# A change to a kernel

A Trainium2 kernel in raw Bass. Each change is traced through the code before it is run; then its result is given, and at the end why.

## The inputs

From the reference program:

~~~python
D_MODEL = 1024
BATCH = 1
SEQ = 2048
DEPTH = 1
D_MIX = D_MODEL
GLA_HEADS = 4
GLA_DV = 128
GLA_DK = 64
GLA_KEY = GLA_HEADS * GLA_DK
GLA_VAL = GLA_HEADS * GLA_DV
GATE_RANK = 16
GATE_TAU = 16.0
CHUNK = 64
CONV_CH = D_MIX - GLA_VAL
CONV_GROUPS = 8
CONV_W = 31
D_FF = 4 * D_MODEL
EPS = 1e-6
OFF_Q = 0
OFF_K = OFF_Q + GLA_KEY
OFF_V = OFF_K + GLA_KEY
OFF_G = OFF_V + GLA_VAL
OFF_A = OFF_G + GLA_VAL
OFF_C = OFF_A + GATE_RANK
D_IN = OFF_C + 2 * CONV_CH
kernel_name = "hybrid_gla_conformer_conv_block"
_drawn_inputs = setup_inputs
def setup_inputs(seed: int = 0) -> dict:
    key = jax.random.key(seed)
    ks = jax.random.split(key, 16)
    f32 = jnp.float32
    nrm = lambda k, shape, s: jax.random.normal(k, shape, f32) * s
    return {
        "x": jax.random.normal(ks[0], (BATCH, SEQ, D_MODEL), f32),
        "norm1_g": 1.0 + nrm(ks[1], (DEPTH, D_MODEL), 0.02),
        "w_in": nrm(ks[2], (DEPTH, D_MODEL, D_IN), D_MODEL ** -0.5),
        "w_gate_up": nrm(ks[3], (DEPTH, GATE_RANK, GLA_KEY), GATE_RANK ** -0.5),
        "b_gate": nrm(ks[4], (DEPTH, GLA_KEY), 0.1),
        "gla_norm_g": 1.0 + nrm(ks[5], (DEPTH, GLA_DV), 0.02),
        "conv_w": nrm(ks[6], (DEPTH, CONV_W, CONV_CH), CONV_W ** -0.5),
        "conv_b": nrm(ks[7], (DEPTH, CONV_CH), 0.02),
        "conv_norm_g": 1.0 + nrm(ks[8], (DEPTH, CONV_CH), 0.02),
        "conv_norm_b": nrm(ks[9], (DEPTH, CONV_CH), 0.02),
        "w_out": nrm(ks[10], (DEPTH, D_MIX, D_MODEL), D_MIX ** -0.5),
        "norm2_g": 1.0 + nrm(ks[11], (DEPTH, D_MODEL), 0.02),
        "w_mlp_in": nrm(ks[12], (DEPTH, D_MODEL, D_FF), D_MODEL ** -0.5),
        "w_mlp_out": nrm(ks[13], (DEPTH, D_FF, D_MODEL), D_FF ** -0.5),
        "final_norm_g": 1.0 + nrm(ks[14], (D_MODEL,), 0.02),
    }
def setup_inputs(seed=0):
    import zlib
    import numpy as np
    out = dict(_drawn_inputs(seed))
    spreads = {}
    factors = {'norm1_g': 2.837,
     'b_gate': 3.227,
     'gla_norm_g': 6.154,
     'conv_b': 12.181,
     'conv_norm_g': 46.253,
     'conv_norm_b': 46.171,
     'norm2_g': 9.822,
     'final_norm_g': 8.237}
    for name, (base, spread) in spreads.items():
        noise = np.random.default_rng([zlib.crc32(name.encode()), seed]).standard_normal(out[name].shape)
        drawn = base * np.exp(spread * noise) if base else spread * noise
        out[name] = __import__('jax').numpy.asarray(drawn.astype(out[name].dtype))
    for name, factor in factors.items():
        out[name] = (out[name] * factor).astype(out[name].dtype)
    return out
~~~

## The kernel

This version passes the check below. Parts that the changes do not touch are left out, as marked.

~~~python
import math
from contextlib import ExitStack
import concourse.bass as bass
from concourse import mybir
F32 = mybir.dt.float32
F32R = mybir.dt.float32r
BF16 = mybir.dt.bfloat16
I32 = mybir.dt.int32
ALU = mybir.AluOpType
ACT = mybir.ActivationFunctionType
P = 128
D_MODEL = 1024
# ... lines 13 to 16 left out
KEY = HEADS * DK
# ... lines 18 to 57 left out
NF = D_FF // FC
UP = 2 * FT
NW = NH * NF
N_PLAIN = 3
NS = NW - N_PLAIN
TURN = NF - N_PLAIN
# ... lines 64 to 66 left out
DOWN_RAW = 3
# ... lines 68 to 241 left out
def hybrid_block(nc, x, norm1_g, w_in, w_gate_up, b_gate, gla_norm_g, conv_w, conv_b, conv_norm_g,
                 conv_norm_b, w_out, norm2_g, w_mlp_in, w_mlp_out, final_norm_g, out):
    with ExitStack() as ctx:
# ... lines 245 to 327 left out
        h12 = over("res_sb", "h12", [P, 4, 512])
        h22 = over("fac", "h22", [P, 4, 512])
        h21 = over("x_nat", "h21", [P, 4, 512])
        mul_hi = {2: xT_hi[:, 0:4, :], 4: xT_hi[:, 4:8, :], 7: hT1_hi[:, 0:4, :], 5: hT1_hi[:, 4:8, :]}
        mul_lo = {2: xT_lo[:, 0:4, :], 4: xT_lo[:, 4:8, :], 7: hT1_lo[:, 0:4, :], 5: hT1_lo[:, 4:8, :]}
        mul_sum = {2: h11[:, :, :], 5: h22[:, :, :]}
# ... lines 334 to 339 left out
        mul_again_src = {2: h11[:, :, :], 3: h12[:, :, :], 7: h21[:, :, :], 5: h22[:, :, :], 1: mul_sum[1], 6: mul_sum[6],
# ... lines 341 to 351 left out
        down_hi = [over(tile, f"down_hi{i}", [P, 512 + HALF], F32R, at) for i, (tile, at) in enumerate(DOWN_AT)]
        down_lo = [over(tile, f"down_lo{i}", [P, 512 + HALF], F32R, at + 6 * KB) for i, (tile, at) in enumerate(DOWN_AT)]
# ... lines 354 to 445 left out
        pre_ok = sem("pre_ok")
# ... lines 447 to 488 left out
        def nth_sum(w, p):
            return len(F_SUMS) * w + F_SUMS.index(p) + 1
# ... lines 491 to 501 left out
        H_BLOCK = dict(h11=h11, h12=h12, h21=h21, h22=h22)
# ... lines 503 to 550 left out
        def sources(steps):
            out = []
            for step in steps:
                name = step[0]
                if name in COLUMNS + COLUMN_HALVES:
                    i = 1 if name in COLUMNS else 0
                    off = (OFF_C + CONV_CH, OFF_C, OFF_Q, OFF_G)[(COLUMNS if i else COLUMN_HALVES).index(name)] + step[1] * P
# ... lines 558 to 578 left out
        def nth_new(n):
            return FIRSTS.index(n)
# ... lines 581 to 585 left out
        def _(sp):
# ... lines 587 to 619 left out
            def v_store(k, part):
                if k in V_ON_DVE:
                    sp.wait_ge(v_lo_v, V_ON_DVE.index(k) + 1)
# ... lines 623 to 704 left out
            def down_load(d):
                p, g = down_of(d), d % NF
                at = d % DOWN_RAW
# ... lines 708 to 710 left out
                pair = down_raw[at][:, 0:D_MODEL]
                if p == 2:
                    sp.dma_start(pair[:, 512:1024], w2_t[:, FT * g, 0:512]).then_inc(d_ld[at], 16)
                elif p == 5:
                    sp.dma_start(pair[:, 512:1024], w2_t[:, FT * g + 1, 512:1024]).then_inc(d_ld[at], 16)
                elif p in (3, 4):
                    c = slice(512, 1024) if p == 3 else slice(0, 512)
                    sp.dma_start(pair.rearrange("p (a c) -> p a c", a=FT),
                                 w2_t[:, FT * g:FT * g + FT, c]).then_inc(d_ld[at], 16)
                elif p == 1:
                    for i in range(FT):
                        c = slice(i * 512, i * 512 + 512)
                        sp.dma_start(pair[:, c], w2_t[:, FT * g + i, c]).then_inc(d_ld[at], 16)
                else:
                    sp.dma_start(pair, w2_t[:, FT * g + (1 if p == 7 else 0), :]).then_inc(d_ld[at], 16)
                sp.wait_ge(f_st[p], (NF + g + 1) * 16)
                sp.dma_start(down_raw[at][:, D_MODEL:].rearrange("p (h c) -> p h c", h=NH),
                             f_kept[p - 1, g, :, :, :]).then_inc(d_ld[at], 16)
# ... lines 729 to 810 left out
        def _(pool):
# ... lines 812 to 852 left out
            def split_lo(n):
                i, slot = nth_new(n), n % SLOTS
                pool.wait_ge(w_hi_ok, i + 1)
                nc.gpsimd.tensor_tensor(w_lo[:, slot, :], w_raw[:, i % STAGES, :], w_hi[:, slot, :].bitcast(F32),
                                        ALU.subtract).then_inc(w_lo_ok, 1)
# ... lines 858 to 860 left out
            def x_rs(b, t):
                pool.wait_ge(x_ssq, b * TT + t + 1)
                nc.gpsimd.tensor_tensor(rstd[:, t:t + 1], ssq[:, t:t + 1], eps_col[:, :], ALU.add).then_inc(x_rstd, 1)
# ... lines 864 to 880 left out
            def nat_rstd(n):
                pool.wait_ge(sq_ok, n + 1)
                nc.gpsimd.tensor_tensor(m_rstd[:, n:n + 1], m_ssq[:, n:n + 1], eps_col[:, :], ALU.add).then_inc(rs_ok, 1)
                pool.wait_ge(rs_ok, 2 * n + 1)
                nc.gpsimd.tensor_tensor(m_rstd[:, n:n + 1], m_rstd[:, n:n + 1], neg_half[:, :], ALU.pow).then_inc(rs_ok, 1)
            def plain_low(w, i):
                pool.wait_ge(up_hi_ok, w * FT + i + 1)
                nc.gpsimd.tensor_tensor(blocks(up_lo[:, i, :]), raw_w[w % 2][:, :, i * P:(i + 1) * P],
                                        blocks(up_hi[:, i, :].bitcast(F32)), ALU.subtract).then_inc(up_lo_ok, 1)
            def f_sum(w, p):
                a, b, op, out = {2: (F12, F22, ALU.add, f_sum12[:, :]), 5: (F11, F21, ALU.add, f_sum5[:, :]),
                                 7: (F21, F22, ALU.subtract, f_tile[:, F21, :]), 1: (F11, F22, ALU.add, f_sum12[:, :]),
                                 6: (F12, F11, ALU.subtract, f_tile[:, F12, :])}[p]
                pool.wait_ge(f_ok[a], w + 1)
                pool.wait_ge(f_ok[b], w + 1)
                if p == 2:
                    pool.wait_ge(cum_ok, NB * PAIRS * TT)
                    wait(pool, f_st[1], w * 16)
                elif p == 1:
                    pool.wait_ge(f_st[2], (w + 1) * 16)
                elif p == 5:
                    wait(pool, f_st[5], w * 16)
                nc.gpsimd.tensor_tensor(out, f_tile[:, a, :], f_tile[:, b, :], op).then_inc(f_sum_ok, 1)
            def late_sums(w, which):
                for p in which:
                    f_sum(w, p)
            def mul_back(tile, hi, lo):
                nc.gpsimd.tensor_tensor(tile[:, :, :], hi.bitcast(F32), lo.bitcast(F32), ALU.add).then_inc(back_g, 1)
            def mul_low(m, src, nth):
                pool.wait_ge(mul_hi_ok, nth)
                nc.gpsimd.tensor_tensor(mul_lo[m], src, mul_hi[m].bitcast(F32),
                                        ALU.subtract).then_inc(mul_lo_g, 1)
            def a_low(j):
                pool.wait_ge(a_hi, j + 1)
                s, q = divmod(j, NQ)
                slot = j % RING
                src = w1_block(group(s), UP_SINGLE[q]) if q in UP_SINGLE else blocks(ring_sum[:, slot, :])
                nc.gpsimd.tensor_tensor(blocks(ring_lo[:, slot, :]), src, blocks(ring_hi[:, slot, :].bitcast(F32)),
                                        ALU.subtract).then_inc(a_lo_g, 1)
            def mul_again(m):
                mul_low(m, mul_again_src[m], len(MUL_FIRST) + MUL_AGAIN.index(m) + 1)
            def up_group(s):
                w = group(s)
                a_low(NQ * s + 3)
                late_sums(w - 1, (5, 7, 1, 6))
                if s == TURN - 1:
                    mul_again(3)
# ... lines 928 to 935 stand in the diff
                    a_low(NQ * (s + 1) + 1)
# ... lines 937 to 942 stand in the diff
                    w_low(2)
                    late_sums(w, (1, 6))
            def up_pass():
                pool.wait_ge(gn_n, NB * HEADS)
                pool.wait_ge(low_ok, (NB + 2) * LOWS)
                mul_back(h22, hT1_hi[:, 4:8, :], hT1_lo[:, 4:8, :])
                pool.wait_ge(xt_pe, (NB + 2) * 2 * TT)
                mul_back(h21, xT_hi[:, 4:8, :], xT_lo[:, 4:8, :])
# ... lines 951 to 958 stand in the diff
                f_sum(2, 2)
                for s in range(NS):
                    up_group(s)
            def w_low(d):
                slot = d % RING
                pool.wait_ge(d_hi, d + 1)
                nc.gpsimd.tensor_tensor(down_lo[slot][:, 0:512], down_raw[d % DOWN_RAW][:, 512:1024],
                                        down_hi[slot][:, 0:512].bitcast(F32), ALU.subtract).then_inc(d_lo_g, 1)
            def add_second(x, n):
                p = DOWN_PRODUCTS[x]
                row, col, op = DOWN_INTO_2[p]
                pool.wait_ge(d_copy, x * NT + n + 1)
                if p == 2:
                    pool.wait_ge(row_ld[1 + 2 * (n // TT)], 32)
                elif p == 3:
                    pool.wait_ge(d_add2, n + 1)
                elif p == 4:
                    pool.wait_ge(d_add, n + 1)
                elif p == 5:
                    pool.wait_ge(d_add, 2 * NT + n + 1)
                elif p == 1:
                    pool.wait_ge(d_add2, NT + n + 1)
                into = result(n, (row, col))
                nc.gpsimd.tensor_tensor(into, into, second[:, n, :], op).then_inc(d_add2, 1)
            def first_rstd(n):
                i = HT + n
                pool.wait_ge(sq_ok, HT + 2 * n + 1)
                nc.gpsimd.tensor_tensor(m_rstd[:, i:i + 1], m_ssq[:, i:i + 1], eps_col[:, :], ALU.add).then_inc(rs_ok, 1)
                pool.wait_ge(rs_ok, 2 * HT + 3 * n + 1)
                nc.gpsimd.tensor_tensor(m_rstd[:, i:i + 1], m_rstd[:, i:i + 1], neg_half[:, :], ALU.pow).then_inc(rs_ok, 1)
            def left_sum(n):
                i = 2 * HT + n
                pool.wait_ge(sq_ok, HT + 2 * n + 2)
                nc.gpsimd.tensor_tensor(m_rstd[:, i:i + 1], m_ssq[:, i:i + 1], eps_col[:, :], ALU.add).then_inc(rs_ok, 1)
            def last_rstd(n):
                i = 3 * HT + n
                pool.wait_ge(sq_ok, HT + 2 * NT + n + 1)
                pool.wait_ge(rs_ok, 2 * HT + 3 * n + 3)
                nc.gpsimd.tensor_tensor(m_rstd[:, i:i + 1], m_ssq[:, i:i + 1], m_rstd[:, i - HT:i - HT + 1],
                                        ALU.add).then_inc(rs_ok, 1)
                pool.wait_ge(rs_ok, 2 * HT + 3 * NT + 2 * n + 1)
                nc.gpsimd.tensor_tensor(m_rstd[:, i:i + 1], m_rstd[:, i:i + 1], neg_half[:, :], ALU.pow).then_inc(rs_ok, 1)
# ... lines 1001 to 1013 left out
            def do(step, b):
# ... lines 1015 to 1044 left out
                elif name == "cn_split" and b < NB - 1:
                    for j in pair(step):
                        pool.wait_ge(cn_part_hi, b * CT + j - 1)
                        nc.gpsimd.tensor_tensor(mix_lo[:, HEADS + j, :], y_sb[:, j, :],
                                                mix_hi[:, HEADS + j, :].bitcast(F32), ALU.subtract).then_inc(cn_part_lo, 1)
                elif name == "gn_square" and b < NB - 1:
                    for h in range(HEADS):
                        pool.wait_ge(gn_sq, 2 * (b * HEADS + h + 1))
                        nc.gpsimd.tensor_tensor(mix_lo[:, h, :], gn_r[:, h, :], mix_hi[:, h, :].bitcast(F32),
                                                ALU.subtract).then_inc(gn_sq_lo, 1)
                elif name == "cn_mean" and step[1] == 1 and b < NB - 1:
                    for j in pair(step):
                        pool.wait_ge(cn_part_hi, b * CT + j + 1)
                        nc.gpsimd.tensor_tensor(mix_lo[:, HEADS + j, :], cn_work(j),
                                                mix_hi[:, HEADS + j, :].bitcast(F32), ALU.subtract).then_inc(cn_part_lo, 1)
# ... lines 1060 to 1063 left out
                elif name == "cn_mixed":
                    for j in pair(step):
                        pool.wait_ge(cn_hi, b * CT + j + 1)
                        nc.gpsimd.tensor_tensor(mix_lo[:, HEADS + j, :], y_sb[:, j, :],
                                                mix_hi[:, HEADS + j, :].bitcast(F32), ALU.subtract).then_inc(cn_lo, 1)
                elif name == "m_split":
                    plain_low(step[1] // FT, step[1] % FT)
                elif name == "gn_mixed":
# ... lines 1072 to 1074 left out
                    for i in trailing(h, HEADS):
                        pool.wait_ge(gn_hi, b * HEADS + i + 1)
                        nc.gpsimd.tensor_tensor(mix_lo[:, i, :], o_sb[:, i, :],
                                                mix_hi[:, i, :].bitcast(F32), ALU.subtract).then_inc(gn_lo, 1)
            def v_low(k):
                pool.wait_ge(v_hi_ok, k + 1)
                nc.gpsimd.tensor_tensor(mix_lo[:, k, :], v_raw[:, k, :], mix_hi[:, k, :].bitcast(F32),
                                        ALU.subtract).then_inc(v_lo_ok, 1)
# ... lines 1083 to 1100 left out
        def _(act):
# ... lines 1102 to 1135 left out
            def nat_copy(n):
                q, t = divmod(n, TT)
                for g in range(2):
                    act.wait_ge(tr_pe, 2 * n + g + 1)
                    act.wait_ge(mul_sum_ok, len(MUL_FIRST))
                    nc.scalar.activation(((h11, h21), (h12, h22))[q][g][:, :, t * P:(t + 1) * P],
# ... lines 1142 to 1183 left out
            def mul_first(m):
                mul_split(m, MUL_FIRST.index(m) + 1, mul_sum[m])
            def mul_again(i):
                m = MUL_AGAIN[i]
                if m == 2:
                    act.wait_ge(tr_ok, 2 * HT)
                elif m == 3:
                    act.wait_ge(pre_ok, 2)
                act.wait_ge(prod_pe, NQ * (TURN - 1) + i + 1)
                mul_split(m, len(MUL_FIRST) + sum(1 for a in MUL_AGAIN[:i + 1] if a in MUL_SUM_AGAIN), mul_again_src[m])
# ... lines 1194 to 1214 left out
                    rectified(s, F22, 1, f_tile[:, F22, :])
                elif k == 4:
                    act.wait_ge(comb_ok, 6 * s + 4)
                    f_free(w, F21)
                    rectified(s, F21, 2, ps[:, UP_BANK[4], :])
                elif k == 5:
                    act.wait_ge(comb_ok, 6 * s + 5)
                    f_free(w, F12)
                    rectified(s, F12, 3, ps[:, UP_BANK[5], :])
                elif k == 6:
                    act.wait_ge(comb_ok, 6 * s + 6)
                    rectified(s, F11, 4, f_tile[:, F11, :])
            def up_pass():
                plain_rectified(1, 0)
                plain_split(2, 0)
                plain_rectified(1, 1)
                mul_first(1)
                plain_rectified(1, 2)
                plain_split(2, 1)
                plain_rectified(1, 3)
                mul_first(3)
                mul_first(6)
                mul_first(4)
                a_split(0)
                a_split(1)
                for e in range(UP):
                    plain_rectified(2, e)
                a_split(2)
                a_split(3)
                for s in range(NS):
                    for k in range(NQ):
                        j = NQ * s + k + LEAD
                        if j == LEAD:
                            pass
                        elif j < NQ * NS:
                            a_split(j)
                        else:
                            down_split(j - NQ * NS)
                        up_slot(s, k)
                        if s == 0 and k == 1:
                            mul_first(7)
                        if k == 3 and 2 <= s <= HT + 1:
# ... lines 1257 to 1264 stand in the diff
                if d < 2:
                    act.wait_ge(mul_lo_v, 8)
                    act.wait_ge(mul_lo_g, 4)
                elif d < RING:
                    act.wait_ge(prod_pe, NQ * (NS - 1) + d)
                else:
                    step_done(act, d - RING)
                nc.scalar.activation(down_hi[d % RING][:, :], down_raw[d % DOWN_RAW][:, 512:2048], ACT.Copy).then_inc(d_hi, 1)
            def second_copy(x, n):
                act.wait_ge(d_add, x * NT + n + 1)
                if x == 0:
                    act.wait_ge(prod_pe, NQ * (NS - 1) + 4)
                else:
                    act.wait_ge(d_add2, (x - 1) * NT + n + 1)
                nc.scalar.activation(second[:, n, :], ps[:, DOWN_BANK[n], :], ACT.Copy).then_inc(d_copy, 1)
            def first_square(n):
                act.wait_ge(d_add, 5 * NT + n + 1)
                act.wait_ge(sq_ok, HT + 2 * n)
                nc.scalar.activation(m_junk[:, :], row_tile(n // TT * HT + n % TT), ACT.Square, scale=D_MODEL ** -0.5,
                                     accum_out=m_ssq[:, HT + n:HT + n + 1]).then_inc(sq_ok, 1)
            def left_square(n):
                act.wait_ge(d_add2, 2 * NT + n + 1)
                act.wait_ge(sq_ok, HT + 2 * n + 1)
                nc.scalar.activation(m_junk[:, 0:512], result(n, (1, 0)), ACT.Square, scale=D_MODEL ** -0.5,
                                     accum_out=m_ssq[:, 2 * HT + n:2 * HT + n + 1]).then_inc(sq_ok, 1)
            def right_square(n):
                act.wait_ge(d_add, 6 * NT + n + 1)
                act.wait_ge(sq_ok, HT + 2 * NT + n)
                nc.scalar.activation(m_junk[:, 0:512], result(n, (1, 1)), ACT.Square, scale=D_MODEL ** -0.5,
                                     accum_out=m_ssq[:, 3 * HT + n:3 * HT + n + 1]).then_inc(sq_ok, 1)
            def left_scale(n):
                act.wait_ge(rs_ok, 2 * HT + 3 * NT + 2 * n + 2)
                act.wait_ge(gain_ok, n + 1)
                nc.scalar.activation(result(n, (1, 0)), result(n, (1, 0)), ACT.Identity,
                                     scale=m_rstd[:, 3 * HT + n:3 * HT + n + 1]).then_inc(fin_a, 1)
            def down_pass():
                for d in range(ND):
                    x, g = divmod(d, NF)
                    if d + LEAD < ND:
                        down_split(d + LEAD)
                    if g == NF - 1 and x < 5:
                        for n in range(NT):
# ... lines 1307 to 1514 left out
        def _(dve):
            dve.wait_ge(g1_ld, 16)
            def tap(m, p, i):
# ... lines 1518 to 1524 left out
                if k == 0:
                    nc.vector.tensor_scalar(bank, u_sb[:, j, 0:BLK], cw_col[:, j, 0:1], cb_col[:, j:j + 1],
                                            ALU.mult, ALU.add).then_inc(tap_ok, 1)
                else:
                    if k == TAPS - 1 and not first(m):
                        dve.wait_ge(cn_lo, m * CT - CT + j + 1)
                    nc.vector.scalar_tensor_tensor(out=y_sb[:, j, :] if k == TAPS - 1 else bank, in0=u_sb[:, j, k:k + BLK],
                                                   scalar=cw_col[:, j, k:k + 1], in1=bank,
                                                   op0=ALU.mult, op1=ALU.add).then_inc(tap_ok, 1)
            def x_nrm(b, t):
                dve.wait_ge(x_rstd, (b * TT + t + 1) * 2)
                if b == NB:
                    dve.wait_ge(g2_ld, 16)
                nc.vector.scalar_tensor_tensor(out=x_tile(b, t), in0=x_tile(b, t),
                                               scalar=rstd[:, t:t + 1], in1=g_row[:, :],
                                               op0=ALU.mult, op1=ALU.mult).then_inc(x_norm, 1)
            def first_norm():
                dve.wait_ge(x_rstd, 2)
                for half, done in ((0, x_half), (1, x_norm)):
                    c = slice(half * 512, half * 512 + 512)
                    nc.vector.scalar_tensor_tensor(out=x_tile(0, 0)[:, c], in0=x_tile(0, 0)[:, c],
                                                   scalar=rstd[:, 0:1], in1=g_row[:, c],
                                                   op0=ALU.mult, op1=ALU.mult).then_inc(done, 1)
            def v_low(k):
                dve.wait_ge(v_hi_ok, k + 1)
                nc.vector.tensor_tensor(mix_lo[:, k, :], v_raw[:, k, :], mix_hi[:, k, :].bitcast(F32),
                                        ALU.subtract).then_inc(v_lo_v, 1)
            def xt_low(b, t, halves=range(2)):
                if b > NB and t == 0:
                    dve.wait_ge(state_ok, NB * TT * HEADS)
                for g in halves:
                    dve.wait_ge(xt_hi_ok, b * 2 * TT + 2 * t + g + 1)
                    src = acc[:, x_banks(b, t)[g], :].rearrange("p (k c) -> p k c", c=P)
                    at = (slice(None), slice(g * 4, g * 4 + 4), slice(t * P, (t + 1) * P))
                    nc.vector.tensor_tensor(x_lo(b)[at], src, x_hi(b)[at].bitcast(F32), ALU.subtract).then_inc(low_ok, 1)
            def nat_normalise(n):
                dve.wait_ge(rs_ok, 2 * (n + 1))
                nc.vector.scalar_tensor_tensor(out=nat[:, :], in0=nat[:, :], scalar=m_rstd[:, n:n + 1],
                                               in1=g_row[:, :], op0=ALU.mult, op1=ALU.mult).then_inc(hn_ok, 1)
            def first_square(e):
                t, q = PLAIN_UP[0][e]
                i = 2 * t + q
                dve.wait_ge(relu_ok, e + 1)
                nc.vector.tensor_tensor(f_tile[:, i, :], f_tile[:, i, :], f_tile[:, i, :], ALU.mult).then_inc(f_ok[i], 1)
            def mul_back(tile, hi, lo):
                nc.vector.tensor_tensor(tile[:, :, :], hi.bitcast(F32), lo.bitcast(F32), ALU.add).then_inc(back_v, 1)
            def mul_add(m):
                a, b, op = MUL_SUM[m]
                nc.vector.tensor_tensor(mul_sum[m], H_BLOCK[a][:, :, :], H_BLOCK[b][:, :, :], op).then_inc(mul_sum_ok, 1)
            def mul_low(m, src, nth):
                dve.wait_ge(mul_hi_ok, nth)
                nc.vector.tensor_tensor(mul_lo[m], src, mul_hi[m].bitcast(F32),
# ... lines 1577 to 1584 stand in the diff
                else:
                    if m == 6:
                        dve.wait_ge(mul_sum_ok, len(MUL_FIRST) + 1)
# ... lines 1588 to 1597 stand in the diff
                    a, b, op = UP_SUM[q]
                    w = group(s)
                    dve.wait_ge(m_ld[w % 2], (w // 2 + 1) * 16)
                    if j < RING:
                        dve.wait_ge(up_pe, N_PLAIN * UP - (1 if j < 2 else 0))
                    else:
                        dve.wait_ge(prod_pe, j - RING + 1)
                    nc.vector.tensor_tensor(blocks(ring_sum[:, j % RING, :]), w1_block(w, a), w1_block(w, b),
                                            op).then_inc(a_sum, 1)
            def a_low(j):
                s, q = divmod(j, NQ)
                if q in LO_ON_DVE:
                    slot = j % RING
                    dve.wait_ge(a_hi, j + 1)
                    src = w1_block(group(s), UP_SINGLE[q]) if q in UP_SINGLE else blocks(ring_sum[:, slot, :])
                    nc.vector.tensor_tensor(blocks(ring_lo[:, slot, :]), src, blocks(ring_hi[:, slot, :].bitcast(F32)),
                                            ALU.subtract).then_inc(a_lo_v, 1)
            def combine(s, k):
                w = group(s)
                bank = ps[:, UP_BANK[k], :]
                done = 6 * s + k - 1
                dve.wait_ge(prod_pe, NQ * s + k + 1)
                wait(dve, comb_ok, done)
                if k == 1:
                    dve.wait_ge(copy_ok, s + 1)
                    ins = nc.vector.tensor_tensor(part_t[:, :], bank, part_v[:, :], ALU.subtract)
                elif k == 2:
                    ins = nc.vector.tensor_tensor(part_v[:, :], bank, part_t[:, :], ALU.add)
                elif k == 3:
                    dve.wait_ge(f_st[4], w * 16)
                    dve.wait_ge(f_sum_ok, nth_sum(w - 1, 1))
                    ins = nc.vector.tensor_tensor(f_tile[:, F22, :], bank, part_v[:, :], ALU.add)
                elif k == 4:
                    ins = nc.vector.tensor_tensor(part_t[:, :], bank, part_t[:, :], ALU.add)
                elif k == 5:
                    ins = nc.vector.tensor_tensor(part_t[:, :], part_t[:, :], bank, ALU.subtract)
                else:
                    dve.wait_ge(f_st[3], w * 16)
                    dve.wait_ge(f_sum_ok, nth_sum(w - 1, 6))
                    ins = nc.vector.tensor_tensor(f_tile[:, F11, :], bank, part_t[:, :], ALU.add)
                ins.then_inc(comb_ok, 1)
            def up_pass():
                dve.wait_ge(h_st, (NB * 2) * 16)
                mul_back(h11, xT_hi[:, 0:4, :], xT_lo[:, 0:4, :])
                dve.wait_ge(h_st, (NB * 2 + 1) * 16)
                dve.wait_ge(low_ok, (NB + 2) * LOWS)
                mul_back(h12, hT1_hi[:, 0:4, :], hT1_lo[:, 0:4, :])
                dve.wait_ge(w_used, LAST_UNIT)
                dve.wait_ge(back_v, 1)
                dve.wait_ge(back_g, 1)
                mul_add(1)
                dve.wait_ge(back_v, 2)
                mul_add(3)
                mul_low(1, mul_sum[1], 1)
                mul_add(6)
                mul_low(6, mul_sum[6], 3)
                dve.wait_ge(back_g, 2)
                dve.wait_ge(up_pe, N_PLAIN * UP - 2)
                mul_add(4)
                a_add(0)
                a_low(0)
                mul_low(4, mul_sum[4], 4)
                a_add(2)
                a_add(3)
                a_low(2)
                mul_add(7)
                for s in range(NS):
                    for k in range(NQ):
                        if k > 0:
                            combine(s, k)
                        j = NQ * s + k + LEAD
                        if j == LEAD:
# ... lines 1670 to 1675 stand in the diff
                            f_low(j - NQ * NS)
                        if s == 0 and k == 2:
# ... lines 1678 to 1691 stand in the diff
                    a, b, op = DOWN_W_SUM[p]
                    tile = down_raw[d % DOWN_RAW]
                    dve.wait_ge(d_ld[d % DOWN_RAW], nth_load(d))
                    nc.vector.tensor_tensor(tile[:, 512:1024], tile[:, a:a + 512], tile[:, b:b + 512], op).then_inc(d_sum, 1)
            def f_low(d):
                slot = d % RING
                dve.wait_ge(d_hi, d + 1)
                nc.vector.tensor_tensor(down_lo[slot][:, 512:], down_raw[d % DOWN_RAW][:, D_MODEL:],
                                        down_hi[slot][:, 512:].bitcast(F32), ALU.subtract).then_inc(d_lo_v, 1)
            def add_first(x, n):
                p = DOWN_PRODUCTS[x]
                dve.wait_ge(d_bank, x * NT + n + 1)
                if p == 2:
                    dve.wait_ge(row_ld[1 + 2 * (n // TT)], 32)
                elif p == 3:
                    dve.wait_ge(row_ld[2 * (n // TT)], 32)
                elif p == 5:
                    dve.wait_ge(d_add, NT + n + 1)
                elif p == 1:
                    dve.wait_ge(d_add2, 3 * NT + n + 1)
                elif p == 7:
                    dve.wait_ge(d_add, 4 * NT + n + 1)
                elif p == 6:
                    dve.wait_ge(d_add2, 4 * NT + n + 1)
                into = result(n, DOWN_INTO[p])
                nc.vector.tensor_tensor(into, ps[:, DOWN_BANK[n], :], into, ALU.add).then_inc(d_add, 1)
            def first_norm_out(n):
                i = HT + n
                tile = row_tile(n // TT * HT + n % TT)
                if n == 0:
                    dve.wait_ge(gf_ld, 16)
                dve.wait_ge(rs_ok, 2 * HT + 3 * n + 2)
                nc.vector.scalar_tensor_tensor(out=tile, in0=tile, scalar=m_rstd[:, i:i + 1], in1=gf_row[:, :],
                                               op0=ALU.mult, op1=ALU.mult).then_inc(fin_v, 1)
            def left_gain(n):
                dve.wait_ge(sq_ok, HT + 2 * n + 2)
                nc.vector.tensor_tensor(result(n, (1, 0)), result(n, (1, 0)), gf_row[:, 0:512], ALU.mult).then_inc(gain_ok, 1)
            def right_norm(n):
                i = 3 * HT + n
                dve.wait_ge(rs_ok, 2 * HT + 3 * NT + 2 * n + 2)
                nc.vector.scalar_tensor_tensor(out=result(n, (1, 1)), in0=result(n, (1, 1)), scalar=m_rstd[:, i:i + 1],
                                               in1=gf_row[:, 512:], op0=ALU.mult, op1=ALU.mult).then_inc(fin_v, 1)
            def down_pass():
# ... lines 1735 to 1750 left out
            def do(step, b):
# ... lines 1752 to 1762 left out
                elif name == "make_wz":
# ... lines 1764 to 1766 left out
                    nc.vector.tensor_tensor(wz[:, :, 1, :], wz_raw[:, :, :], wz[:, :, 0, :].bitcast(F32),
                                            ALU.subtract).then_inc(wz_ok, 1)
                    nc.vector.tensor_tensor(w_up[Z_HI_AGAIN, :], w_up_raw[Z_HI_AGAIN, :], w_up[Z_HI_AGAIN, :].bitcast(F32),
                                            ALU.subtract).then_inc(wz_ok, 1)
                elif name == "z":
                    dve.wait_ge(z_ok, 2 * (b + 1))
                    nc.vector.tensor_tensor(z_parts[Z_LO, :], acc[0:2 * RANK, 0, :], z_parts[Z_HI, :].bitcast(F32),
                                            ALU.subtract).then_inc(z_lo_ok, 1)
# ... lines 1775 to 1777 left out
                elif name == "gate":
# ... lines 1779 to 1782 left out
                    nc.vector.tensor_scalar(cum[:, j, :], acc[:, 0, :], bg_col[:, j:j + 1], 0.0,
                                            ALU.add, ALU.min).then_inc(gate_min, 1)
                elif name == "decay":
                    dve.wait_ge(gate_act, b * 4 + 4)
                    dve.wait_ge(gate_min, (b + 1) * PAIRS)
                    for j in range(PAIRS):
                        for c in range(TT):
                            t = slice(c * P, (c + 1) * P)
                            nc.vector.tensor_tensor_scan(cum[:, j, t], cum[:, j, t], log1p_t[:, j, t], 0.0,
                                                         ALU.add, ALU.subtract).then_inc(cum_ok, 1)
# ... lines 1793 to 1798 left out
                elif name == "out_done":
# ... lines 1800 to 1802 left out
                    for t in range(TT):
# ... lines 1804 to 1807 left out
                        nc.vector.tensor_tensor(rows[:, t, :], acc[:, out_bank(b, half, t), :], rows[:, t, :],
                                                ALU.add).then_inc(sum_ok, 1)
                elif name == "gla_expo":
# ... lines 1811 to 1818 left out
                    for lv, s in enumerate(LEVELS):
# ... lines 1820 to 1823 left out
                        nc.vector.tensor_tensor(f5[:, :, :, 0, :], ref, c5[:, :, :, 0, :], ALU.subtract)
                        nc.vector.tensor_tensor(f5[:, :, :, 1, :], c5[:, :, :, 1, :], ref, ALU.subtract)
                    nc.vector.tensor_tensor(fac[:, NL, :, :], cc[:, :, P - 1:P].broadcast_to([P, PAIRS, P]), cc,
                                            ALU.subtract).then_inc(expo_ok, 1)
# ... lines 1828 to 1852 left out
                elif name == "gla_out":
# ... lines 1854 to 1857 left out
                    for h in range(HEADS):
                        a, r = h // 2, slice(h % 2 * DK, h % 2 * DK + DK)
                        nc.vector.scalar_tensor_tensor(out=state[r, h, :], in0=state[r, h, :],
                                                       scalar=decay[r, c % 2, a:a + 1],
                                                       in1=acc[r, 7, KEY + a * DV:KEY + (a + 1) * DV],
                                                       op0=ALU.mult, op1=ALU.add).then_inc(state_ok, 1)
                elif name == "cn_mean":
                    for j in pair(step):
                        dve.wait_ge(cn_mean_pe, b * CT + j + 1)
                        nc.vector.tensor_tensor(y_sb[:, j, :], y_sb[:, j, :], acc[:, cn_bank(b, j), :],
                                                ALU.subtract).then_inc(cn_dev, 1)
                    for j in pair(step) if b == NB - 1 and step[1] == 1 else ():
                        dve.wait_ge(cn_part_hi, b * CT + j + 1)
                        nc.vector.tensor_tensor(mix_lo[:, HEADS + j, :], cn_work(j),
                                                mix_hi[:, HEADS + j, :].bitcast(F32), ALU.subtract).then_inc(cn_part_lo, 1)
                elif name == "cn_split" and b == NB - 1:
                    for j in pair(step):
                        dve.wait_ge(cn_part_hi, b * CT + j - 1)
                        nc.vector.tensor_tensor(mix_lo[:, HEADS + j, :], y_sb[:, j, :],
                                                mix_hi[:, HEADS + j, :].bitcast(F32), ALU.subtract).then_inc(cn_part_lo, 1)
                elif b == NB - 1 and name in ("cn_rstd", "cn_mixed") and step[1] == 1:
                    for j in pair(step):
# ... lines 1880 to 1883 left out
                        else:
                            dve.wait_ge(cn_hi, b * CT + j + 1)
                            dve.wait_ge(cn_lo, b * CT + j)
                            nc.vector.tensor_tensor(mix_lo[:, HEADS + j, :], y_sb[:, j, :],
                                                    mix_hi[:, HEADS + j, :].bitcast(F32), ALU.subtract).then_inc(cn_lo, 1)
# ... lines 1889 to 1910 left out
        def _(pe):
# ... lines 1912 to 1983 left out
            def product(s, q):
                j, m = NQ * s + q, UP_PRODUCTS[q]
                pe.wait_ge(*((a_lo_g, upto(j, LO_ON_POOL)) if q in LO_ON_POOL else (a_lo_v, upto(j, LO_ON_DVE))))
                if s in (0, TURN):
# ... lines 1988 to 2065 left out
            def do(step, b):
# ... lines 2067 to 2073 left out
                elif name == "conv_gate_a":
                    m, j = b + 1, step[1]
                    if j == 0:
# ... lines 2077 to 2079 left out
                        elif not first(b):
                            pe.wait_ge(sum_ok, b * LOWS - TT + 1 + OUT_BANK[1].index(CONV_BANK[0]))
# ... lines 2082 to 2084 left out
                elif name == "conv_in_a":
# ... lines 2086 to 2090 left out
                    elif not first(b):
                        pe.wait_ge(sum_ok, b * LOWS - TT + 1 + OUT_BANK[1].index(CONV_BANK[1]))
# ... lines 2093 to 2210 left out
                elif name == "gla_scores":
# ... lines 2212 to 2223 left out
                    for i in range(2):
                        lv = 2 * part + i
                        for a in range(PAIRS):
                            if lv < NL:
                                at = i * KEY + a * P
                                ins = nc.tensor.matmul(acc[:, S_BANK, at:at + P], ke[:, lv, a, :],
# ... lines 2230 to 2277 left out
            def v_parts(k):
                if k in V_ON_DVE:
                    pe.wait_ge(v_lo_v, V_ON_DVE.index(k) + 1)
# ... lines 2281 to 2301 left out
            v_part(0, range(6, 8))
            v_part(1, range(6, 8))
            pe.wait_ge(low_ok, 5)
            v_part(2, range(0, 4))
            pe.wait_ge(low_ok, 6)
            x_tr(0, 3)
            v_part(2, range(4, 8))
            pe.wait_ge(low_ok, 8)
            v_part(3, range(0, 8))
            run(do)
            up_pass()
            down_pass()
CONSTS = 16 * (1 + Z_ROWS // RANK + 4 + 1)
V_ON_DVE = (2, 3, 5, )
WARM_UPS = 22
MADE_IDENT = 4
MADE_PLAIN = MADE_IDENT + 8
MADE = 17 + P // CONV_GROUP + 1 + 2 * NL
QK_BANK = [1, 1, 1, 0]
FIRST_QK_BANK = [1, 4, 5, 0]
G_BANK = [4, 5, 4, 5]
X_BANKS = [(0, 1), (4, 5), (0, 1), (4, 5)]
OUT_BANK = [(0, 1, 4, 5), (0, 1, 4, 5)]
CONV_BANK = (0, 1)
Y_BANK = (3, 6)
S_BANK = 2
LAST_OUT_BANK = [(2, 7, 3, 6), (4, 5, 0, 1)]
FIRST_UP = [(0, 0), (1, 0), (0, 1), (1, 1)]
FIRST_UP_BANK = (0, 1, 4, 5)
UP_PRODUCTS = (2, 3, 1, 6, 4, 5, 7)
UP_SUM = {0: ((1, 0), (1, 1), ALU.add), 2: ((0, 0), (1, 1), ALU.add), 3: ((1, 0), (0, 0), ALU.subtract),
          5: ((0, 0), (0, 1), ALU.add), 6: ((0, 1), (1, 1), ALU.subtract)}
UP_SINGLE = {1: (0, 0), 4: (1, 1)}
UP_BANK = (2, 3, 6, 7, 2, 3, 6)
LO_ON_POOL = (1, 3, 6)
LO_ON_DVE = (0, 2, 4, 5)
PLAIN_UP = [[(0, 0), (1, 0), (0, 1), (1, 1)], [(0, 0), (0, 1), (1, 0), (1, 1)], [(0, 0), (1, 0), (0, 1), (1, 1)]]
PLAIN_UP_BANK = [(0, 1, 4, 5), (2, 3, 6, 7), (0, 1, 4, 5)]
F11, F12, F21, F22 = range(4)
F_SUMS = (2, 5, 7, 1, 6)
TR_BANKS = [(0, 1), (4, 5)]
MUL_SUM = {1: ("h11", "h22", ALU.add), 3: ("h12", "h22", ALU.subtract), 6: ("h11", "h12", ALU.add),
           4: ("h21", "h11", ALU.subtract), 7: ("h21", "h22", ALU.add)}
# ... lines 2345 to 2350 stand in the diff
ROWS_ORDER = (1, 3, 0, 2)
DOWN_BANK = (0, 1, 4, 5, 7, 2, 3, 6)
DOWN_W_SUM = {3: (0, 512, ALU.subtract), 4: (512, 0, ALU.subtract), 1: (0, 512, ALU.add), 7: (0, 512, ALU.add),
              6: (0, 512, ALU.add)}
DOWN_INTO = {2: (1, 0), 3: (0, 1), 4: (0, 0), 5: (0, 1), 1: (0, 0), 7: (0, 0), 6: (1, 1)}
DOWN_INTO_2 = {2: (1, 1, ALU.subtract), 3: (1, 1, ALU.add), 4: (1, 0, ALU.add), 5: (0, 0, ALU.subtract),
               1: (1, 1, ALU.add)}
V_BANK = [4, 5, 1, 0]
FIRST_X_BANKS = [(2, 3), (6, 7), (2, 3), (6, 7)]
FIRST_V_STORE = 8
FIRST_V_BANK = [0, 1, 4, 5]
GN_BANK = [2, 7, 2, 7]
PARTS = (NL + 1) // 2
_INS = ["x", "norm1_g", "w_in", "w_gate_up", "b_gate", "gla_norm_g", "conv_w", "conv_b", "conv_norm_g",
        "conv_norm_b", "w_out", "norm2_g", "w_mlp_in", "w_mlp_out", "final_norm_g"]
_PER_CHANNEL = ["b_gate", "gla_norm_g", "conv_w", "conv_b", "conv_norm_g", "conv_norm_b"]
def kernel(**inputs):
    import numpy as np
    import concourse.bacc as bacc
    from concourse.bass_utils import run_bass_kernel_spmd
    nc = bacc.Bacc("TRN2", target_bir_lowering=False, num_devices=1)
    arrays, args = {}, []
    for name in _INS:
        a = np.ascontiguousarray(inputs[name])
        if name != "final_norm_g":
            a = a.reshape(a.shape[1:])
        if name in _PER_CHANNEL:
            a = a.reshape(a.shape[:-1] + (-1, P))
            a = np.ascontiguousarray(np.moveaxis(a, (-1, -2), (0, 1)))
        arrays[f"in_{name}"] = a
        args.append(nc.dram_tensor(f"in_{name}", a.shape, mybir.dt.from_np(a.dtype), kind="ExternalInput").ap())
    out = nc.dram_tensor("out_h", [SEQ, D_MODEL], F32, kind="ExternalOutput").ap()
    hybrid_block(nc, *args, out)
    r = run_bass_kernel_spmd(nc, [arrays], core_ids=[0])
    return r.results[0]["out_h"].reshape(1, SEQ, D_MODEL)
~~~

## The check

Each version is built for the chip and then run in the instruction-level simulator with its race detector on. The run must end, and the outputs must be finite and agree with the reference within bounds. A version can fail by a data race, a semaphore race, a deadlock, NaN or inf, wrong values, a read of memory that it has not written, or a refusal by the build. The simulator fills memory that was never written with NaN and refuses most reads of bytes that still belong to an earlier tile.

## Change 1, to the kernel above

~~~diff
--- before.py
+++ after.py
@@ -928,8 +928,6 @@
                 elif s == TURN:
                     mul_again(5)
                 a_low(NQ * s + 6)
-                if s == TURN - 1:
-                    mul_again(6)
                 if 1 <= s <= HT:
                     nat_rstd(s - 1)
                 if s < NS - 1:
@@ -937,6 +935,8 @@
                 else:
                     w_low(0)
                 f_sum(w, 2)
+                if s == TURN - 1:
+                    mul_again(6)
                 if s == NS - 1:
                     w_low(1)
                     late_sums(w, (5, 7))
@@ -951,8 +951,8 @@
                 f_sum(0, 2)
                 late_sums(0, (5, 7, 1, 6))
                 plain_low(2, 0)
+                plain_low(2, 1)
                 mul_low(3, mul_sum[3], 2)
-                plain_low(2, 1)
                 f_sum(1, 2)
                 late_sums(1, (5, 7, 1, 6))
                 a_low(1)
@@ -1257,8 +1257,8 @@
                             nat_copy(s - 2)
                         if k == 4 and 1 <= s <= HT:
                             nat_square(s - 1)
-                        if s == TURN - 1:
-                            mul_again(k)
+                        if (s - TURN, k) in MUL_SPLIT_AT:
+                            mul_again(MUL_SPLIT_AT.index((s - TURN, k)))
             def down_split(d):
                 act.wait_ge(d_ld[d % DOWN_RAW], nth_load(d))
                 wait(act, d_sum, sums_before(d + 1))
@@ -1577,8 +1577,8 @@
                                         ALU.subtract).then_inc(mul_lo_v, 1)
             def low_again(m):
                 mul_low(m, mul_again_src[m], len(MUL_FIRST) + MUL_AGAIN.index(m) + 1)
-            def add_again(i):
-                m = MUL_AGAIN[i]
+            def add_again(m):
+                i = MUL_AGAIN.index(m)
                 dve.wait_ge(prod_pe, NQ * (TURN - 1) + i + 1)
                 if m == 1:
                     ins = nc.vector.tensor_tensor(mul_sum[1], h11[:, :, :], h22[:, :, :], ALU.add)
@@ -1588,10 +1588,29 @@
                     src, op = (h12, ALU.add) if m == 6 else (h21, ALU.subtract)
                     ins = nc.vector.tensor_tensor(mul_sum[m], src[:, :, :], mul_sum[1], op)
                 ins.then_inc(mul_sum_ok, 1)
-            def pre_sums():
+            def pre_sum(tile, op):
                 dve.wait_ge(tr_ok, 2 * HT)
-                nc.vector.tensor_tensor(h12[:, :, :], h12[:, :, :], h22[:, :, :], ALU.subtract).then_inc(pre_ok, 1)
-                nc.vector.tensor_tensor(h21[:, :, :], h21[:, :, :], h22[:, :, :], ALU.add).then_inc(pre_ok, 1)
+                nc.vector.tensor_tensor(tile[:, :, :], tile[:, :, :], h22[:, :, :], op).then_inc(pre_ok, 1)
+            def turn(s, k):
+                at = (s - TURN, k)
+                if at == (-3, 0):
+                    pre_sum(h12, ALU.subtract)
+                elif at == (-2, 0):
+                    pre_sum(h21, ALU.add)
+                elif at == (-1, 1):
+                    low_again(2)
+                elif at == (-1, 3):
+                    add_again(1)
+                elif at == (-1, 5):
+                    add_again(6)
+                elif at == (-1, 6):
+                    add_again(4)
+                elif at == (0, 0):
+                    low_again(1)
+                elif at == (0, 2):
+                    low_again(4)
+                elif at == (0, 4):
+                    low_again(7)
             def a_add(j):
                 s, q = divmod(j, NQ)
                 if q in UP_SUM:
@@ -1670,6 +1689,7 @@
                             pass
                         elif j < NQ * NS:
                             a_add(j)
+                            turn(s, k)
                             a_low(j)
                         else:
                             w_add(j - NQ * NS)
@@ -1678,14 +1698,6 @@
                             mul_low(7, mul_sum[7], 5)
                         if k == 6 and 1 <= s <= HT:
                             nat_normalise(s - 1)
-                        if s == TURN - 2 and k == 3:
-                            pre_sums()
-                        elif s == TURN - 1 and k in (2, 3, 4):
-                            add_again(k)
-                        if s == TURN - 1 and k in (1, 5, 6):
-                            low_again({1: 2, 5: 1, 6: 4}[k])
-                        elif s == TURN and k == 1:
-                            low_again(7)
             def w_add(d):
                 p = down_of(d)
                 if p in DOWN_W_SUM:
@@ -2345,6 +2357,7 @@
 MUL_SUM_AGAIN = (1, 6, 4)
 MUL_FIRST = (1, 3, 6, 4, 7)
 MUL_AGAIN = (2, 3, 1, 6, 4, 5, 7)
+MUL_SPLIT_AT = ((-1, 0), (-1, 2), (-1, 3), (-1, 5), (-1, 6), (0, 0), (0, 1))
 MUL_LO_FIRST = {3: ("g", 1), 1: ("v", 1), 6: ("v", 2), 4: ("v", 3), 7: ("v", 4)}
 MUL_LO_AGAIN = {3: ("g", 2), 6: ("g", 3), 5: ("g", 4), 2: ("v", 5), 1: ("v", 6), 4: ("v", 7), 7: ("v", 8)}
 DOWN_PRODUCTS = (2, 3, 4, 5, 1, 7, 6)
~~~

### Trace

**Step 1. The hunks in order.**
- Pool `up_group`: at `s == TURN - 1`, `mul_again(6)` moves from behind `a_low(NQ * s + 6)` to behind `f_sum(w, 2)`. It writes `mul_lo[6]` and raises `mul_lo_g`.
- Pool `up_pass`: `plain_low(2, 1)` (`up_lo[:, 1, :]`, `up_lo_ok`) goes ahead of `mul_low(3, ...)`.
- ACT: the seven `mul_again(i)` are spread over `MUL_SPLIT_AT`.
- DVE: `add_again` takes m. `pre_sums` becomes `pre_sum(tile, op)`. `turn(s, k)` schedules pre-sums, adds and lows (`pre_ok`, `mul_sum_ok`, `mul_lo_v`).
- DVE loop: `turn` is called between `a_add(j)` and `a_low(j)`, and the old calls are removed.
- A new constant, `MUL_SPLIT_AT`.

**Step 2. Constants.** `if j == LEAD: pass` after `a_split(0..3)` gives LEAD = 3. The waits in `down_split` fit RING = 4. NQ = 7. FT = 2 and `w2_t` has 32 row tiles, so NF = 16, TURN = 13, NS = 29. HT = 8 (half of 16 token tiles). These are inferred where the lines are left out. The turn then covers s = 10 to 13.

**Step 3. Order of ACT splits.** The slots are (12,0) i=0 m=2; (12,2) i=1 m=3; (12,3) i=2 m=1; (12,5) i=3 m=6; (12,6) i=4 m=4; (13,0) i=5 m=5; (13,1) i=6 m=7. The tuple has seven distinct entries in increasing order, so each split is issued once and `mul_hi_ok` reaches 6 to 12 in MUL_AGAIN order. Consumers use `len(MUL_FIRST) + MUL_AGAIN.index(m) + 1`: 6, 7, 8, 9, 10, 11, 12. They match. Overwriting `mul_hi[m]` stays behind `act.wait_ge(prod_pe, NQ * (TURN - 1) + i + 1)`, that is 84+i+1, the last old-half product with that operand.

**Step 4. Pre-sums moved to s = 10 and s = 11. Can h12 still be receiving transposed rows?** `nat_copy` runs on ACT for s = 2 to 9 at k = 3. `pre_sum` waits `tr_ok` for 2*HT, the same total that m=2 awaits. Can that wait block for ever? ACT at (9,3) needs `a_split(69)`, whose sum DVE adds at (9,3), and the combines up to there. DVE has passed these before (10,0). The transposes on PE are in lines left out, but nothing printed makes them need DVE at (10,0); the last `nat_normalise` is at (8,6). The first-half sums read h12 and h21 before the copies, which wait `mul_sum_ok` 5. No printed reader wants the raw second-half h12 or h21 afterwards. The arithmetic is h12-h22 and h21+h22, each done once, and `pre_ok` still totals 2.

**Step 5. Is the read of h12 in `add_again(6)` safe behind the same engine's write?** The Trainium skill says DVE needs a wait for same-engine read-after-write (VectorE page, DRAIN section). Between (10,0) and (12,5) are combines waiting on `comb_ok` values raised by later DVE instructions, beginning with combine(10,2), which waits for combine(10,1). For h21, written at (11,0) and read at (12,6), combine(11,2) serves. Both are ordered through the in-order queue and those waits.

**Step 6. The three adds.** `add_again(1)` at (12,3) has i=2 and waits 87; combine(12,3) already waited 88. `add_again(6)` at (12,5) has i=3 and waits 88, and also `mul_sum_ok` 6 for `mul_sum[1]`. `add_again(4)` at (12,6) has i=4 and waits 89. The values are (h12-h22)+(h11+h22) and (h21+h22)-(h11+h22), both right. The counts 6, 7, 8 match ACT's `len(MUL_FIRST) + sum(...)`: i=2 wants 6, i=3 wants 7, i=4 and later want 8.

Where `mul_sum[1]`, `[6]` and `[4]` lie is in lines left out. If a sum shares bytes with its `mul_lo`, a low taken too early would destroy `mul_sum[1]`. `low_again(1)` is at (13,0), behind both adds that read it.

**Step 7. DVE lows.** The order is 2, 1, 4, 7, giving `mul_lo_v` 5, 6, 7, 8 as in MUL_LO_AGAIN.
- (12,1) low 2 waits hi 6, from ACT (12,0). ACT there needs `a_split(87)`, summed by DVE at (12,0), and prod 85. It closes.
- (13,0) low 1 waits hi 8, from ACT (12,3), whose sum is DVE's at (12,3).
- (13,2) low 4 waits hi 10, from ACT (12,6). That needs `a_split(93)`, whose `a_add(93)` precedes `turn` in the same trip, and sum 8 from that `turn`.
- (13,4) low 7 waits hi 12, from ACT (13,1), which needs nothing of DVE past (13,1).

**Step 8. Does PE starve in group 13?** Products use m = 2, 3, 1, 6, 4, 5, 7. DVE blocks at combine(13,k) for product k. Product 2 (m=1) needs low 1 at (13,0), before combine(13,2). Product 4 (m=4) needs low 4 at (13,2), before combine(13,3). Product 6 (m=7) needs low 7 at (13,4), before combine(13,5). ACT at (13,0) runs `up_slot(13,0)` before m=5; that may want product 0, whose operands are only m=2 and the ring. Its m=5 serves product 5. No cycle. The later lows therefore arrive in time, though with less slack.

**Step 9. Pool at s = 12.** The order is `a_low(87)`, late sums, `mul_again(3)`, `a_low(90)`, `a_low(92)`, `f_sum(w, 2)`, `mul_again(6)`. `mul_again(3)` now waits for ACT (12,2), where `pre_ok` is long 2. ACT (12,2) needs combines up to (12,2) and `a_split(89)`. The late sums needed by combine(12,3) are issued earlier on Pool. `a_low(90)` is needed for product(12,6), and nothing ACT does by (12,2) depends on that product.

`f_sum(w, 2)` needs F12 from ACT at (12,5). `mul_again(6)` then needs hi 9, the split ACT does in that same slot, after sum 7 from DVE (12,5). DVE reaches it after product(12,5), independent of the Pool work behind. `a_low(92)`, wanted by product(13,1), now comes ahead of m=6 rather than behind. Product(13,3) needs m=6, before which nothing on Pool depends on group 13. `mul_lo_g` goes 3, 6, 5 as 2, 3, 4: unchanged.

**Step 10. `plain_low(2, 1)` without the extra wait.** Formerly `mul_hi_ok` 2 stood in front of it, implying ACT had passed `plain_rectified(1, 3)`. Now only `up_hi_ok` 6 guards the overwrite of `up_lo[:, 1, :]`, which PE reads for group 1. ACT's `plain_split(2, 1)` overwrites `up_hi[:, 1, :]`, read by the same group-1 units, so it has to wait for PE itself; its body is left out. Pool's `plain_low(2, 0)` and the `m_split` calls have just this guard. A mid-unit signal that frees hi but not lo is not visible in the printed lines. ACT issues `plain_split(2, 1)` before `mul_first(3)`, so the swapped Pool order cannot block.

**Step 11. Remaining places.** `turn` is inside `j < NQ * NS`, true at s = 13. Old `add_again(k)` and `pre_sums()` callers are gone. `MUL_SPLIT_AT` is a module global. Operands keep shape [P, 4, 512] on the same engines. `down_split` waits `mul_lo_v` 8 and `mul_lo_g` 4, both still the totals, so the tiles overlaid later stay protected.

**Step 12. Weighing.** No fault follows from the printed lines. The riskiest new access is Pool's earlier write of `up_lo[:, 1, :]`, closed by `pool.wait_ge(up_hi_ok, w * FT + i + 1)` together with the unseen wait in `plain_split`. Next is the later `low_again(1)`, closed by `dve.wait_ge(mul_hi_ok, nth)` and its place before combine(13,2). The forecast is a pass.

Verdict before the run: it passes the check (chance of passing: 87 in 100).

### Result

The version passed the check.

## Why change 1 passed

A near version deadlocked:

~~~text
DeadlockException: Deadlock detected!
simulate(): machine quiescent with 8 timeline(s) still parked — deadlock:
  Core 0: DVE waits for ACT, ACT waits for DVE.
  Core 0: DVE is stuck at I-10235 (TensorTensor, kernel.py:1632): a_hi (Sem221) is 91 and must be >= 92. ACT I-6053 (Activation, kernel.py:1206) would add 1, but comes 2 instructions after I-6050, where ACT is stuck; 111 more instructions would add to it.
  Core 0: ACT is stuck at I-6050 (Activation, kernel.py:1183): mul_sum_ok (Sem229) is 6 and must be >= 7. DVE I-10241 (TensorTensor, kernel.py:1589) would add 1, but comes 4 instructions after I-10235, where DVE is stuck; 1 more instruction would add to it.
[cut]
~~~

From that version to this one:

~~~diff
--- before.py
+++ after.py
@@ -1258,6 +1258,6 @@
                         if k == 4 and 1 <= s <= HT:
                             nat_square(s - 1)
-                        if s == TURN - 1:
-                            mul_again(k)
+                        if (s - TURN, k) in MUL_SPLIT_AT:
+                            mul_again(MUL_SPLIT_AT.index((s - TURN, k)))
             def down_split(d):
                 act.wait_ge(d_ld[d % DOWN_RAW], nth_load(d))
@@ -2358,4 +2358,5 @@
 MUL_FIRST = (1, 3, 6, 4, 7)
 MUL_AGAIN = (2, 3, 1, 6, 4, 5, 7)
+MUL_SPLIT_AT = ((-1, 0), (-1, 2), (-1, 3), (-1, 5), (-1, 6), (0, 0), (0, 1))
 MUL_LO_FIRST = {3: ("g", 1), 1: ("v", 1), 6: ("v", 2), 4: ("v", 3), 7: ("v", 4)}
 MUL_LO_AGAIN = {3: ("g", 2), 6: ("g", 3), 5: ("g", 4), 2: ("v", 5), 1: ("v", 6), 4: ("v", 7), 7: ("v", 8)}
~~~

The place that could break is ACT's wait for a sum that DVE adds late. DVE's `turn` adds m=6 at (-1, 5), so `mul_sum_ok` reaches 7 only there. The near version kept `if s == TURN - 1: mul_again(k)`, so ACT asked for 7 at s=12, k=3.

The message fits. `a_hi` is 91, so splits 0 to 90 are done, and 90 is ACT's split of (12,3). DVE wants 92 in `a_low(91)`, issued at (12,4) because 91 is q=0, in `LO_ON_DVE`. Split 91 stands behind ACT's stuck `mul_again(3)`. The add of m=6 stands behind DVE's `a_low(91)`. `mul_sum_ok` is 6: five first sums plus m=1.

`MUL_SPLIT_AT` puts i=3 at (-1, 5). ACT has then issued splits 91 and 92, DVE passes `a_low(91)`, and `turn` raises 7. For i=4 at (-1, 6), ACT issues split 93 first and DVE calls `turn(s, k)` before `a_low(93)`. The earlier kernel was protected by `add_again(k)` at k in (2, 3, 4), the slots of ACT's own splits. The rule is the code's: each engine issues in order, so a wait may not stand ahead of what its producer needs.

On a chip. No chip run of this version is shown, and a pass in the simulator leaves that open.

The trace in hindsight. The forecast was right. Steps 6, 7 and 9 decided it: sum 7 from DVE (12,5), the m=6 split in that same slot, and `a_add(93)` with sum 8 ahead of `a_low(93)`. The trace did not test the pair that the near version hangs on, `a_low(91)` at DVE (12,4) against a wait for sum 7 on ACT, and step 12 ranked the `up_lo` write above it. Step 2 inferred its constants. The message supports two: 91 done, 1 and 111 more make 203, which is 7 times 29. Step 10 rested on the left-out body of `plain_split`; the pass settles that doubt for the checker. Step 6's aliasing of the sums rested on left-out lines too.

To carry over. When sums move to later slots on one in-order engine, recompute for each consumer's wait whether work queued behind it, such as the next ring split, is needed by the producer before it reaches that sum.
